# A change to a kernel

A Trainium2 kernel in raw Bass. Each change is traced through the code before it is run; then its result is given, and at the end why.

## The inputs

From the reference program:

~~~python
D_MODEL = 1024
BATCH = 1
SEQ = 256
DEPTH = 1
DEC_BATCH = 8
DEC_SEQ = 8
PAST_LEN = 2048
PAGE_SIZE = 128
D_CONF = D_MODEL
CONF_KERNEL = 31
D_SSM = D_MODEL
SSM_HEAD_DIM = 64
SSM_HEADS = D_SSM // SSM_HEAD_DIM
SSM_GROUPS = 2
SSM_HPG = SSM_HEADS // SSM_GROUPS
SSM_STATE = 128
SSM_CONV = 4
SSD_CHUNK = 128
XBC_DIM = D_SSM + 2 * SSM_GROUPS * SSM_STATE
D_MIX = D_CONF + D_SSM
IN_COLS = 2 * D_CONF + D_SSM + XBC_DIM + SSM_HEADS
MOE_GROUPS = 4
EXPERTS_PER_GROUP = 8
N_EXPERTS = MOE_GROUPS * EXPERTS_PER_GROUP
TOP_K_INNER = 2
D_EXPERT = D_MODEL // 2
EPS = 1e-6
kernel_name = 'hymba_conformer_ssd_hmoe_step'
~~~

The reference program's inputs, by name, type and shape:

~~~text
x_prompt: float32 [1, 256, 1024]
x_sample: float32 [8, 8, 1024]
state_conf_conv: float32 [1, 8, 30, 1024]
state_ssm_conv: float32 [1, 8, 3, 1536]
state_ssm: float32 [1, 8, 16, 64, 128]
ln_mix: float32 [1, 1024]
w_in: float32 [1, 1024, 4624]
conf_dw_w: float32 [1, 31, 1024]
conf_dw_b: float32 [1, 1024]
conf_ln_g: float32 [1, 1024]
conf_ln_b: float32 [1, 1024]
ssm_conv_w: float32 [1, 4, 1536]
ssm_conv_b: float32 [1, 1536]
ssm_dt_bias: float32 [1, 16]
ssm_a_log: float32 [1, 16]
ssm_d: float32 [1, 16]
ssm_norm_g: float32 [1, 1024]
w_out: float32 [1, 2048, 1024]
ln_ffn: float32 [1, 1024]
router_group_w: float32 [1, 1024, 4]
router_group_b: float32 [1, 4]
router_expert_w: float32 [1, 4, 1024, 8]
router_expert_b: float32 [1, 4, 8]
expert_w_gate: float32 [1, 32, 1024, 512]
expert_w_up: float32 [1, 32, 1024, 512]
expert_w_down: float32 [1, 32, 512, 1024]
ln_final: float32 [1024]
~~~

## The kernel

This version passes the check below. Parts that the changes do not touch are left out, as marked.

~~~python
from contextlib import ExitStack
import concourse.bass as bass
from concourse import mybir
ALU = mybir.AluOpType
ACT = mybir.ActivationFunctionType
AX = mybir.AxisListType
F32 = mybir.dt.float32
I32 = mybir.dt.int32
P = 128
D = 1024
KD = D // P
TP = 256
NB, TB = 8, 8
TS = NB * TB
T = TP + TS
TILES = [(0, 128), (128, 128), (256, 64)]
NC = D // P
KW = 31
HIST = KW - 1
SW = 4
SH = SW - 1
H, HD, NS, G = 16, 64, 128, 2
XBC = D + 2 * G * NS
XC_N = XBC // P
C_UA, C_UB, C_Z, C_X, C_DT = 0, D, 2 * D, 3 * D, 3 * D + XBC
SEQ_W = HIST + TB
U_W = HIST + TP + NB * SEQ_W
XSEQ_W = SH + TB
X_W = SH + TP + NB * XSEQ_W
EPS = 1e-6
NE, EG, NG = 32, 8, 4
FE = 512
CAP = 64
MAXPASS = T // CAP
NC_POOL = 6
BIG = 8192.0
R = 6
UNIT = 4096
UNITS = ["ub0", "ua0", "ub1", "ua1", "x0", "x1", "x2", "z0", "z1", "o0", "o1", "o2", "o3"]
N_MIX = len(UNITS)
R_DWB, R_LNG, R_LNB, R_NG, N_PAR = KW, KW + 1, KW + 2, KW + 3, KW + 4
def bank_jobs():
    jobs = [(("xt", r, q), "dve") for r in range(3) for q in range(2)]
    for c in range(NC):
        jobs += [(("in", "b", c), "act")]
        if c == 0:
            jobs += [(("par",), "act"), (("spar",), "act")]
            jobs += [(("cst", h, q), "act") for h in range(2) for q in range(2)]
        jobs += [(("in", "a", c), "act")]
    jobs += [(("in", "dt", 0), "act")]
    for c in range(XC_N):
        jobs += [(("in", "x", c), "act")]
        if c == 0:
            jobs += [(("dtT",), "act")]
        if c == 1:
            jobs += [(("ut", q), "act") for q in range(2)] + [(("us", q), "act") for q in range(2)]
    for c in range(NC):
        jobs += [(("in", "z", c), "act")]
        if c == 1:
            jobs += [(("xtail", q), "act") for q in range(3)] + [(("xs", q), "act") for q in range(3)]
    jobs += [(("mean",), "dve")]
    for r in range(3):
        jobs += [(("xT", r, q), "dve") for q in range(2)] + [(("bT", r), "dve")]
        jobs += [(("acum", r), "dve"), (("cb", r), "dve")]
        jobs += [(("seg", r, q), "dve") for q in range(4)]
        if r == 0:
            jobs += [(("var",), "act")]
        if r > 0:
            jobs += [(("eb", r, q), "act") for q in range(2 if r < 2 else 1)]
        if r == 1:
            jobs += [(("hpT", q), "act") for q in range(2)]
        if r == 1:
            jobs += [(("yo", q), "dve") for q in range(2)]
        if r < 2:
            jobs += [((kind, r, q), "act" if r == 0 else "dve") for kind in ("yd", "st") for q in range(2)]
    jobs += [(("yds",), "dve")]
    jobs += [(("h0T", 0, q), "act") for q in range(2)]
    for c in range(NC):
        if c + 1 < NC:
            jobs += [(("h0T", c + 1, q), "act") for q in range(2)]
        jobs += [(("sts", c, q), "dve") for q in range(2)]
        jobs += [(("yos", c), "dve")]
    jobs += [(("rms",), "act")]
    jobs += [(("rms1",), "act")]
    jobs += [(("out", r, q), "dve") for r in range(2) for q in range(2)] + [(("outs",), "dve")]
    jobs += [(("h2", r, q), "dve") for r in range(3) for q in range(2)]
    jobs += [(("lg",), "dve"), (("rank",), "dve"), (("slots",), "dve")]
    return jobs
JOBS = bank_jobs()
J = {name: n for n, (name, _) in enumerate(JOBS)}
RANK = {}
# ... lines 92 to 94 left out
def build(nc, A, O):
    hn_dram = nc.dram_tensor("hn_scratch", (T, D), F32).ap()
    ye_dram = nc.dram_tensor("ye_scratch", (T * 4, D // 2), F32).ap()
    with ExitStack() as ctx:
        def sb(name, shape, dt=F32):
            return ctx.enter_context(nc.sbuf_tensor(name, shape, dt))
        sems = {}
        def S(name):
            if name not in sems:
                sems[name] = ctx.enter_context(nc.semaphore("s_" + name))
            return sems[name]
        bank = [ctx.enter_context(nc.psum_tensor(f"bank{i}", [P, 512], F32)) for i in range(8)]
        ring = sb("ring", [P, R, UNIT])
# ... lines 108 to 112 left out
        vv = sb("vv", [P, NC, T])
# ... lines 114 to 120 left out
        before = sb("before", [P, P])
# ... lines 122 to 175 left out
        gat = [t[0:CAP, D:2 * D] for t in (yf, vf)]
        last_gate = rb[:, 0:UNIT]
        xgt = [ra[:, 2560 + 512 * b:3072 + 512 * b].rearrange("p (k s) -> p k s", k=KD) for b in range(2)]
        hidt = [ra[:, 3584 + 256 * b:3840 + 256 * b].rearrange("p (k s) -> p k s", k=4) for b in range(2)]
        sil = [zf[0:CAP, 512 * b:512 * b + 512] for b in range(2)]
        hid = [zf[0:CAP, 1024 + 512 * b:1536 + 512 * b] for b in range(2)]
        yo = [yf[:, 512 * b:512 * b + 512] for b in range(2)]
# ... lines 183 to 186 left out
        def moe(n):
            at[0] += n
            assert at[0] <= NC * U_W + KD * T
            return ra[:, at[0] - n:at[0]]
# ... lines 191 to 201 left out
        cnt, wsl = moe(NE), moe(NE + 1)
        gidx = moe(NE + 2).bitcast(I32)
        sidx = moe(NE + 1).bitcast(I32)
        gcur = [moe(1).bitcast(I32) for _ in range(2)]
        scur = [moe(1).bitcast(I32) for _ in range(2)]
        mcount = moe(1).bitcast(I32)
        sel0 = r3(moe(3 * CAP))
        wait_word = moe(6)
        M_SSUM, M_G1, M_M1, M_M2, M_E, M_R, M_W1, M_W2, M_S1, M_S2, M_T = range(11)
        def toks(r):
            return slice(TILES[r][0], TILES[r][0] + TILES[r][1])
        def bc(ap, shape):
            return ap.to_broadcast(shape)
        def wait(eng, sem, value):
            if isinstance(value, int) and value <= 0:
                return
            eng.wait_ge(sem, value)
        def wait_apart(eng, sem, value):
            eng.wait_ge(S("ident"), 1)
            eng.wait_ge(sem, value)
        filled = S("filled")
        free = {"act": S("act_read"), "dve": S("dve_read")}
        def take(pe, *name):
            n = J[name]
            if n >= 8:
                pe.wait_ge(free[JOBS[n - 8][1]], RANK[n - 8] + 1)
            return bank[n % 8]
        def got(eng, *name):
            eng.wait_ge(filled, J[name] + 1)
            return bank[J[name] % 8]
        def read_of(name):
            n = J[name]
            return free[JOBS[n][1]], RANK[n] + 1
        def after_read(eng, *name):
            eng.wait_ge(*read_of(name))
        ring_in = [S(f"ring_in{s}") for s in range(R)]
        def landed(eng, unit):
            n = UNITS.index(unit)
            eng.wait_ge(ring_in[n % R], 16 * (n // R + 1))
            return ring[:, n % R, :]
        slot_pre = [len([n for n in range(N_MIX) if n % R == s]) for s in range(R)]
        u_slot = [(N_MIX + m) % R for m in range(R)]
        ctx.enter_context(nc.allow_non_contiguous_dma(reason="small parameters and state rows"))
        block = ctx.enter_context(nc.Block())
        w_in = A["w_in"][0].rearrange("(p k) c -> p k c", k=KD)
        w_out = A["w_out"][0].rearrange("(c p) n -> p c n", p=P)
        def expert_src(m, e):
            w = [A["expert_w_gate"], A["expert_w_up"], A["expert_w_down"]][m % 3]
            v = w[0, bass.ds(e, 1)].rearrange("e a b -> (e a) b")
            return v.rearrange("(p k) f -> p (k f)", p=P)
        @block.sync
        def _(sp_):
            def load_x(r, sem):
                t0, n = TILES[r]
                src = A["x_prompt"][0, t0:t0 + n, :] if r < 2 else A["x_sample"].rearrange("b t d -> (b t) d")
                sp_.dma_start(xt[0:n, r, :], src).then_inc(sem, 16)
            for r in range(3):
                load_x(r, S(f"x_in{r}"))
            sp_.dma_start(lnmix[:, :], A["ln_mix"].rearrange("a (p k) -> (a p) k", k=KD)).then_inc(S("mix_in"), 16)
            last = {"ub0": ("in", "a", 3), "ua0": ("in", "a", 3), "ub1": ("in", "a", 7), "ua1": ("in", "a", 7),
                    "x0": ("in", "x", 3), "x1": ("in", "x", 7), "x2": ("in", "x", 11),
                    "z0": ("in", "z", 3), "z1": ("in", "z", 7)}
            col = {"ub": C_UB, "ua": C_UA, "x": C_X, "z": C_Z}
            def slot_free(n):
                if n >= R:
                    old = UNITS[n - R]
                    if old == "o3":
                        sp_.wait_ge(filled, J[("outs",)] + 1)
                    elif old[0] == "o":
                        sp_.wait_ge(S("wo_used"), int(old[1]) + 1)
                    else:
                        sp_.wait_ge(filled, J[last[old]] + 1)
            for n, unit in enumerate(UNITS):
                slot_free(n)
                kind, i = unit[:-1], int(unit[-1])
                if kind == "o":
                    dst, src = ring[:, n % R, :].rearrange("p (c n) -> p c n", c=4), w_out[:, 4 * i:4 * i + 4, :]
                else:
                    c0 = col[kind] + 512 * i
                    dst, src = ring[:, n % R, :].rearrange("p (k c) -> p k c", k=KD), w_in[:, :, c0:c0 + 512]
                sp_.dma_start(dst, src).then_inc(ring_in[n % R], 16)
                if n == 1:
                    ld = lambda dst, src: sp_.dma_start(dst, src).then_inc(S("par_in"), 16)
                    ld(pst[0:KW, :], A["conf_dw_w"][0])
                    for row, name in ((R_DWB, "conf_dw_b"), (R_LNG, "conf_ln_g"), (R_LNB, "conf_ln_b"),
                                      (R_NG, "ssm_norm_g")):
                        ld(pst[row:row + 1, :], A[name])
                    ld(sst[0:SW, :], A["ssm_conv_w"][0])
                    ld(sst[SW:SW + 1, :], A["ssm_conv_b"])
                    ld(sstate, A["state_ssm_conv"][0].rearrange("b t c -> (b t) c"))
                    for h in range(2):
                        ld(cstate[h], A["state_conf_conv"][0, 4 * h:4 * h + 4].rearrange("b t c -> (b t) c"))
            def first_expert_unit(m):
                slot_free(N_MIX + m)
                sp_.dma_start(ring[:, u_slot[m], :], expert_src(m, m // 3)).then_inc(ring_in[u_slot[m]], 16)
            pair = lambda t, c: t[0, :, 2 * c:2 * c + 2].rearrange("b h p n -> (h p) b n")
            for c in range(NC):
                if c % 4 == 0:
                    slot_free(N_MIX + c // 4)
                sp_.dma_start(h0[c], pair(A["state_ssm"], c)).then_inc(S(f"h0_in{c}"), 16)
            sp_.wait_ge(S("hp_done"), 1)
            sp_.dma_start(O["new_ssm_prompt"][0, 0].rearrange("(c h) p n -> (h p) c n", c=NC), hp)\
                .then_inc(S("hp_out"), 16)
            for c in range(NC):
                sp_.wait_ge(S("h0_new"), c + 1)
                sp_.dma_start(pair(O["new_ssm_sample"], c), h0[c]).then_inc(S(f"h0_out{c // 4}"), 16)
                if c == 5:
                    sp_.wait_ge(S("h0_out0"), 64)
                    first_expert_unit(0)
            sp_.wait_ge(filled, J[("sts", NC - 1, 1)] + 1)
            for r in range(3):
                load_x(r, S("x_again"))
            sp_.wait_ge(S("h0_out1"), 64)
            first_expert_unit(1)
            sp_.wait_ge(S("y_done"), 1)
            sp_.dma_start(last_gate, expert_src(0, NE - 1)).then_inc(S("last_gate_in"), 16)
            for m in range(2, R):
                first_expert_unit(m)
            def expert_unit(i, m):
                b = m // 3
                sp_.wait_ge(S("gu_done") if m % 3 < 2 else S("dn_done"), 2 * i + b - 1)
                sp_.dma_start(ring[:, u_slot[m], :], expert_src(m, 2 * i + b)).then_inc(ring_in[u_slot[m]], 16)
            with sp_.Fori(1, NE // 2 - 1) as i:
                for m in range(R):
                    expert_unit(i, m)
            for m in (0, 1, 2, 4, 5):
                expert_unit(NE // 2 - 1, m)
            sp_.wait_ge(S("count_ready"), 1)
            over = sp_.value_load(mcount[0:1, 0:1], min_val=0, max_val=T)
            with sp_.If(over > CAP):
                sp_.wait_ge(S("dn_done"), NE)
                with sp_.Fori(0, MAXPASS - 1) as q:
                    with sp_.Fori(0, NE) as e:
                        sp_.wait_ge(S("sl_next"), q * NE + e + 1)
                        for m in range(3):
                            sp_.dma_start(ring[:, m, :], expert_src(m, e)).then_inc(S("sl_w"), 16)
            sp_.wait_ge(S("ye_all"), 1)
            sp_.wait_ge(S("dn_done"), NE)
            ye_tok = ye_dram.rearrange("(t c) n -> t (c n)", c=4)
            for r, (t0, n) in enumerate(TILES):
                sp_.dma_start(ring[0:n, r, 0:2 * D], ye_tok[t0:t0 + n, :]).then_inc(S(f"ye_in{r}"), 16)
            for r, (t0, n) in enumerate(TILES):
                sp_.wait_ge(S("y_final"), r + 1)
                dst = O["y_prompt"][0, t0:t0 + n, :] if r < 2 else O["y_sample"].rearrange("b t d -> (b t) d")
                sp_.dma_start(dst, xt[0:n, r, :]).then_inc(S("y_out"), 16)
            sp_.wait_ge(S("y_out"), 48)
            sp_.wait_ge(S("hp_out"), 16)
        @block.gpsimd
        def _(pool):
            own = [0]
            def link(ins):
                own[0] += 1
                ins.then_inc(S("pool_own"), 1)
                pool.wait_ge(S("pool_own"), own[0])
# ... lines 356 to 448 left out
            link(pool.memset(halfrow[CAP:P, :], 2 * BIG + 1))
            pool.memset(gidx, int(BIG))
            pool.memset(sidx, int(2 * BIG)).then_inc(S("rconst"), 1)
            pool.wait_ge(filled, J[("outs",)] + 1)
            link(pool.memset(gat[1], 0.0))
            pool.wait_ge(S("rinv"), 1)
            for r, (t0, n) in enumerate(TILES):
                pool.tensor_tensor(hn[0:n, r, :], xt[0:n, r, :], bc(rst[0:n, 3 + r:4 + r], [n, D]), ALU.mult)\
                    .then_inc(S("hn"), 1)
            pool.wait_ge(S("hn_out"), 48)
            pool.wait_ge(S("idx"), 1)
            def carry_wait(w):
                pool.tensor_tensor(wait_word[:, w:w + 1], halfrow, halfrow, ALU.add)
            def gather_dma(b):
                pool.indirect_dma_start(gat[b], None, hn_dram[:, :],
                                        bass.IndirectOffsetOnAxis(ap=gcur[b][0:CAP, 0:1], axis=0),
                                        bounds_check=T - 1, oob_is_err=False).then_inc(S(f"gath{b}"), 16)
            def scatter_dma(b, sem):
                pool.indirect_dma_start(ye_dram[:, :], bass.IndirectOffsetOnAxis(ap=scur[b][:, 0:1], axis=0),
                                        yo[b], None, bounds_check=4 * T - 1, oob_is_err=False)\
                    .then_inc(sem, 16)
            pool.tensor_copy(gcur[1], gidx[:, 1:2]).then_inc(S("cur"), 1)
            pool.wait_ge(S("cur"), 1)
            gather_dma(1)
            def expert(i, b):
                e = 2 * i + b
                pool.wait_ge(S("xg_T"), e + 1)
                pool.tensor_copy(gcur[b], gidx[:, bass.ds(e + 2, 1)])
                wait(pool, S(f"scat{b}"), 16 * i)
                pool.tensor_copy(scur[b], sidx[:, bass.ds(e, 1)]).then_inc(S("cur"), 1)
                pool.wait_ge(S("cur"), e + 2)
                carry_wait(0)
                gather_dma(b)
                pool.wait_ge(S("yo"), e + 1)
                carry_wait(1)
                scatter_dma(b, S(f"scat{b}"))
            for b in range(2):
                expert(0, b)
            with pool.Fori(1, NE // 2) as i:
                for b in range(2):
                    expert(i, b)
            pool.wait_ge(S("gath0"), 16 * (NE // 2))
            pool.wait_ge(S("gath1"), 16 * (NE // 2 + 1))
            for b in range(2):
                pool.wait_ge(S(f"scat{b}"), 16 * NE // 2)
            over = pool.value_load(mcount[0:1, 0:1], min_val=0, max_val=T)
            with pool.If(over > CAP):
                pool.memset(gat[0], 0.0).then_inc(S("sl_next"), 1)
                with pool.Fori(0, MAXPASS - 1) as q:
                    pool.wait_ge(S("sl_idx"), q + 1)
                    carry_wait(2)
                    with pool.Fori(0, NE) as e:
                        n = q * NE + e
                        pool.tensor_copy(gcur[0], gidx[:, bass.ds(e, 1)]).then_inc(S("sl_cur"), 1)
                        pool.tensor_copy(scur[0], sidx[:, bass.ds(e, 1)]).then_inc(S("sl_cur"), 1)
                        pool.wait_ge(S("sl_cur"), 2 * n + 2)
                        carry_wait(3)
                        pool.indirect_dma_start(gat[0], None, hn_dram[:, :],
                                                bass.IndirectOffsetOnAxis(ap=gcur[0][0:CAP, 0:1], axis=0),
                                                bounds_check=T - 1, oob_is_err=False).then_inc(S("sl_g"), 16)
                        pool.wait_ge(S("sl_y"), n + 1)
                        carry_wait(4)
                        scatter_dma(0, S("sl_sc"))
                        pool.wait_ge(S("sl_sc"), 16 * (n + 1))
                        carry_wait(5)
                        pool.memset(gcur[1], 0).then_inc(S("sl_next"), 1)
            pool.memset(gat[0], 0.0).then_inc(S("ye_all"), 1)
        @block.tensor
        def _(pe):
            pe.wait_ge(S("ident"), 1)
            for r, (t0, n) in enumerate(TILES):
                pe.wait_ge(S("xn"), r + 1)
                for q in range(2):
# ... lines 522 to 525 left out
            pe.wait_ge(*read_of(("xt", 2, 1)))
            def project(name, unit, c):
                pt = take(pe, *name)
                if unit is None:
                    w, m = wdt, H
                else:
                    w, m = landed(pe, unit).rearrange("p (k c) -> p k c", k=KD)[:, :, P * c:P * c + P], P
                for k in range(KD):
                    ins = pe.matmul(pt[0:m, 0:T], w[:, k, :], ht[:, k, :], start=k == 0, stop=k == KD - 1)
                ins.then_inc(filled, 1)
# ... lines 536 to 693 left out
            def states_T(c):
                pe.wait_ge(S(f"h0_in{c}"), 16)
                for q in range(2):
                    pt = take(pe, "h0T", c, q)
                    for k in range(4):
                        ins = pe.transpose(pt[:, P * k:P * k + P], h0[c][:, 4 * q + k, :], ident[:, :])
                    ins.then_inc(filled, 1)
# ... lines 701 to 719 left out
            def out_rows(c, r, q):
                w = landed(pe, f"o{c // 4}").rearrange("p (c n) -> p c n", c=4)[:, c % 4, 512 * q:512 * q + 512]
                mix = vv[:, c, toks(r)] if c < NC else yt[:, c - NC, toks(r)]
                dst = ob[2 * r + q][:, :] if r < 2 else ob[4][64 * q:64 * q + 64, :]
                return pe.matmul(dst, mix, w, start=c == 0, stop=c == 2 * NC - 1)
            def gated_norm():
                pe.wait_ge(S("ysq"), 1)
                for g, name in enumerate(("rms", "rms1")):
                    pt = take(pe, name)
                    for k in range(4):
                        ins = pe.matmul(pt[:, 0:T], ones[:, :], sq[:, 4 * g + k, :], start=k == 0, stop=k == 3)
                    ins.then_inc(filled, 1)
# ... lines 732 to 772 left out
            def slot_values(pt):
                for n_, (r, w) in enumerate([(r, w) for r in range(3) for w in range(2)]):
                    n = TILES[r][1]
                    ins = pe.matmul(pt[:, 0:3 * NE], osel[0:n, r, w, :],
                                    val[w][0:n, r, :, :].rearrange("p c e -> p (c e)"), start=n_ == 0, stop=n_ == 5)
                return ins
            pe.wait_ge(S("osel"), 1)
            slot_values(take(pe, "slots")).then_inc(filled, 1)
            after_read(pe, "slots")
            pe.wait_ge(free["act"], len([1 for _, who in JOBS if who == "act"]))
            def tokens_T(b):
                for k in range(KD):
                    ins = pe.transpose(bank[2 + b][:, CAP * k:CAP * k + CAP], gat[b][:, k:D:KD], ident[0:CAP, 0:CAP])
                return ins
            def carry_wait(b):
                pe.transpose(bank[2 + b][:, 0:P], ident[:, :], ident[:, :])
            def gate_up(b, wg, wu):
                for k in range(KD):
                    st = dict(start=k == 0, stop=k == KD - 1)
                    pe.matmul(bank[b][0:CAP, :], xgt[b][:, k, :], wg[:, FE * k:FE * k + FE], **st)
                    ins = pe.matmul(bank[b][CAP:P, :], xgt[b][:, k, :], wu[:, FE * k:FE * k + FE], **st)
                return ins
            def hidden_T(b):
                for k in range(4):
                    ins = pe.transpose(bank[4 + b][:, CAP * k:CAP * k + CAP], hid[b][:, k:FE:4], ident[0:CAP, 0:CAP])
                return ins
            def down(b, wd):
                for k in range(4):
                    for q in range(2):
                        ins = pe.matmul(bank[6 + b][CAP * q:CAP * q + CAP, :], hidt[b][:, k, :],
                                        wd[:, D * k + 512 * q:D * k + 512 * q + 512], start=k == 0, stop=k == 3)
                return ins
            pe.wait_ge(S("sel0"), 1)
            pe.wait_ge(S("hn"), 3)
            for r, (t0, n) in enumerate(TILES):
                for q in range(2):
                    ins = pe.matmul(bank[2][CAP * q:CAP * q + CAP, :], sel0[0:n, r, :], hn[0:n, r, 512 * q:512 * q + 512],
                                    start=r == 0, stop=r == 2)
            ins.then_inc(S("picked"), 1)
            pe.wait_ge(S("first_rows"), 1)
            tokens_T(0).then_inc(S("xg_T"), 1)
            def expert(i, b, last=False):
                e = 2 * i + b
                m = [u_slot[3 * b + j] for j in range(3)]
                gate = last_gate if last else ring[:, m[0], :]
                if last:
                    pe.wait_ge(S("last_gate_in"), 16)
                else:
                    pe.wait_ge(ring_in[m[0]], 16 * (slot_pre[m[0]] + 1) + 16 * i)
                pe.wait_ge(ring_in[m[1]], 16 * (slot_pre[m[1]] + 1) + 16 * i)
                pe.wait_ge(S("xgt"), e + 1)
                wait(pe, S("hid"), e - 1)
                gate_up(b, gate, ring[:, m[1], :]).then_inc(S("gu_done"), 1)
                pe.wait_ge(S(f"gath{1 - b}"), 16 * (i + 1))
                wait(pe, S("xgt"), e)
                carry_wait(1 - b)
                tokens_T(1 - b).then_inc(S("xg_T"), 1)
                wait_apart(pe, S("hid"), e + 1)
                wait(pe, S("hidt"), e - 1)
                hidden_T(b).then_inc(S("hid_T"), 1)
                pe.wait_ge(ring_in[m[2]], 16 * (slot_pre[m[2]] + 1) + 16 * i)
                pe.wait_ge(S("hidt"), e + 1)
                wait(pe, S("yo"), e - 1)
                down(b, ring[:, m[2], :]).then_inc(S("dn_done"), 1)
            for b in range(2):
                expert(0, b)
            with pe.Fori(1, NE // 2 - 1) as i:
                for b in range(2):
                    expert(i, b)
            for b in range(2):
                expert(NE // 2 - 1, b, last=b == 1)
            over = pe.value_load(mcount[0:1, 0:1], min_val=0, max_val=T)
            with pe.If(over > CAP):
                pe.wait_ge(S("xgt"), NE + 1)
                pe.wait_ge(S("yo"), NE)
                with pe.Fori(0, MAXPASS - 1) as q:
                    pe.wait_ge(S("sl_osel"), q + 1)
                    slot_values(bank[0]).then_inc(S("sl_slots"), 1)
                    wait_apart(pe, S("sl_idx"), q + 1)
                    with pe.Fori(0, NE) as e:
                        n = q * NE + e
                        pe.wait_ge(S("sl_g"), 16 * (n + 1))
                        carry_wait(0)
                        tokens_T(0).then_inc(S("sl_xT"), 1)
                        pe.wait_ge(S("sl_x"), n + 1)
                        pe.wait_ge(S("sl_w"), 48 * (n + 1))
                        gate_up(0, ring[:, 0, :], ring[:, 1, :]).then_inc(S("sl_gu"), 1)
                        wait_apart(pe, S("sl_hid"), n + 1)
                        hidden_T(0).then_inc(S("sl_hT"), 1)
                        pe.wait_ge(S("sl_hidt"), n + 1)
                        down(0, ring[:, 2, :]).then_inc(S("sl_dn"), 1)
        @block.scalar
        def _(act):
            act.wait_ge(S("eps"), 1)
            for r, (t0, n) in enumerate(TILES):
                act.wait_ge(S(f"x_in{r}"), 16)
                act.activation(yf[0:n, D:2 * D], xt[0:n, r, :], ACT.Square, accum_out=ssq[0:n, r:r + 1])\
# ... lines 870 to 913 left out
            def rows_out(dst, pt, q):
                act.activation(dst[:, 512 * q:512 * q + 512], pt[0:dst.shape[0], :], ACT.Copy)\
                    .then_inc(free["act"], 1)
# ... lines 917 to 1010 left out
            act.activation(sq, yt[:, :, :], ACT.Square).then_inc(S("ysq"), 1)
            for g, name in enumerate(("rms", "rms1")):
                pt = got(act, name)
                act.activation(rs[:, g, :], pt[:, 0:T], ACT.Sqrt, scale=1.0 / (D // G), bias=ssq[:, 7:8])\
                    .then_inc(free["act"], 1)
            for r, (t0, n) in enumerate(TILES):
                act.wait_ge(S("x2"), r + 1)
                act.activation(xcf[0:n, 0:D], xt[0:n, r, :], ACT.Square, accum_out=ssq[0:n, r:r + 1])\
                    .then_inc(S("sq2"), 1)
                act.wait_ge(S("sq2"), r + 1)
            act.activation(rst[:, 0:3], ssq[:, 0:3], ACT.Sqrt, scale=1.0 / D, bias=ssq[:, 7:8]).then_inc(S("rt2"), 1)
            act.dma_start(gfin, A["ln_final"].rearrange("(a d) -> a d", a=1).to_broadcast([P, D])).then_inc(S("gfin_in"), 16)
            for r, (t0, n) in enumerate(TILES):
                act.wait_ge(S("hn"), r + 1)
                act.dma_start(hn_dram[t0:t0 + n, :], hn[0:n, r, :]).then_inc(S("hn_out"), 16)
            act.wait_ge(S("g_in"), 1)
            act.activation(sg4[:, :, :], sg4[:, :, :], ACT.Exp).then_inc(S("g_exp"), 1)
            act.wait_ge(S("e_in"), 1)
            act.activation(cols[:, M_E, :], cols[:, M_T, :], ACT.Exp).then_inc(S("e_exp"), 1)
            def expert(i, b):
                e = 2 * i + b
                act.wait_ge(S("gu_done"), e + 1)
                wait(act, S("hid"), e - 1)
                act.activation(sil[b], bank[b][0:CAP, :], ACT.Silu).then_inc(S("sil"), 1)
                act.wait_ge(S("hid_T"), e + 1)
                wait(act, S("dn_done"), e - 1)
                act.activation(hidt[b], bank[4 + b][:, 0:4 * CAP].rearrange("p (k s) -> p k s", k=4), ACT.Copy)\
                    .then_inc(S("hidt"), 1)
            for b in range(2):
                expert(0, b)
            with act.Fori(1, NE // 2) as i:
                for b in range(2):
                    expert(i, b)
            over = act.value_load(mcount[0:1, 0:1], min_val=0, max_val=T)
            with act.If(over > CAP):
                with act.Fori(0, MAXPASS - 1) as q:
                    with act.Fori(0, NE) as e:
                        n = q * NE + e
                        act.wait_ge(S("sl_gu"), n + 1)
                        act.activation(sil[0], bank[0][0:CAP, :], ACT.Silu).then_inc(S("sl_sil"), 1)
                        act.wait_ge(S("sl_hT"), n + 1)
                        act.activation(hidt[0], bank[4][:, 0:4 * CAP].rearrange("p (k s) -> p k s", k=4), ACT.Copy)\
                            .then_inc(S("sl_hidt"), 1)
            for r, (t0, n) in enumerate(TILES):
                act.wait_ge(S("x3"), r + 1)
                act.activation(yf[0:n, D:2 * D], xt[0:n, r, :], ACT.Square, accum_out=ssq[0:n, r:r + 1])\
# ... lines 1057 to 1063 left out
        def _(dve):
            own = [0]
            def link(ins):
                own[0] += 1
                ins.then_inc(S("dve_own"), 1)
                dve.wait_ge(S("dve_own"), own[0])
# ... lines 1070 to 1073 left out
            link(dve.reciprocal(rst[:, 3:6], rst[:, 0:3]))
            for r, (t0, n) in enumerate(TILES):
                dve.tensor_scalar(xt[0:n, r, :], xt[0:n, r, :], rst[0:n, 3 + r:4 + r], None, ALU.mult)\
                    .then_inc(S("xn"), 1)
            dve.wait_ge(S("mix_in"), 16)
# ... lines 1079 to 1084 left out
            def conv(src, dst, w, bias_row, taps, chunks, ready, sem, step):
                n = 0
                for c0 in range(0, chunks, 2):
                    ready(c0 + 1)
                    for k in range(taps):
                        for c in (c0, c0 + 1):
# ... lines 1091 to 1094 left out
                            else:
                                dve.wait_ge(step, n if k == taps - 1 and c > c0 else n - 1)
                                ins = stt(o, v, w[:, c, k:k + 1], o, ALU.mult, ALU.add)
                            if k < taps - 1:
# ... lines 1099 to 1113 left out
            def conv_seqs(src, dst, w, bias_row, taps, chunks, sem, step):
                n = 0
                for k in range(taps):
                    for c in chunks:
# ... lines 1118 to 1121 left out
                        else:
                            dve.wait_ge(step, n - len(chunks) + 1)
                            ins = stt(o, v, w[:, c, k:k + 1], o, ALU.mult, ALU.add)
                        ins.then_inc(step, 1)
# ... lines 1126 to 1149 left out
            for r, (t0, n) in enumerate(TILES):
# ... lines 1151 to 1158 left out
                pt = got(dve, "acum", r)
                dve.tensor_scalar(na[0:n, :], pt[0:n, 0:2 * H], -1.0, None, ALU.mult).then_inc(free["dve"], 1)
                pt = got(dve, "cb", r)
                tt_(cbm[0:n, :, 0:n], pt[0:n, 0:2 * P].rearrange("p (g i) -> p g i", g=G)[:, :, 0:n],
# ... lines 1163 to 1270 left out
            def col(n):
                return cols[:, n, :]
            def wide(n, w):
                return bc(cols[:, n, :].unsqueeze(2), [P, 3, w])
            def first_max(vals, w, mx, out, desc, tmp_):
                link(dve.tensor_reduce(col(mx), vals, AX.X, ALU.max))
                link(tt_(tmp_, vals, wide(mx, w), ALU.is_equal))
                link(tt_(tmp_, tmp_, bc(desc.unsqueeze(1), [P, 3, w]), ALU.mult))
                link(dve.tensor_reduce(col(M_T), tmp_, AX.X, ALU.max))
                link(tt_(out, tmp_, wide(M_T, w), ALU.is_equal))
# ... lines 1281 to 1315 left out
            for ee, m in ((e1, M_S1), (e2, M_S2)):
                link(tt_(t32, ee, pos, ALU.mult))
                link(dve.tensor_reduce(col(m), t32, AX.X, ALU.add))
            for w, (ee, mw) in enumerate(((e1, M_W1), (e2, M_W2))):
                link(dve.tensor_scalar(col(M_T), tokid.unsqueeze(1)[:, 0, :], -BIG, None, ALU.add))
                tt_(val[w][:, :, 0, :], ee, wide(M_T, NE), ALU.mult)
                link(dve.tensor_scalar(col(M_E), tokid, 2.0, float(w) - BIG, ALU.mult, ALU.add))
                tt_(val[w][:, :, 1, :], ee, wide(M_E, NE), ALU.mult)
                link(tt_(val[w][:, :, 2, :], ee, wide(mw, NE), ALU.mult))
            def slot_select():
                for r in range(3):
                    for w, m in enumerate((M_S1, M_S2)):
                        ins = dve.tensor_scalar(osel[:, r, w, :], slotno, cols[:, m, r:r + 1], None, ALU.is_equal)
                return ins
            def slot_indices(pt):
                dve.tensor_scalar(gidx[:, 0:NE], pt[:, 0:NE], BIG, None, ALU.add)
                dve.tensor_scalar(sidx[:, 0:NE], pt[:, NE:2 * NE], 2.0, halfrow, ALU.mult, ALU.add)
                return dve.tensor_copy(wsl[:, 0:NE], pt[:, 2 * NE:3 * NE])
            slot_select().then_inc(S("osel"), 1)
            dve.wait_ge(S("osel"), 1)
            for r in range(3):
                ins = dve.tensor_scalar(sel0[:, r, :], osel[:, r, 0, 0:CAP], e1[:, r, 0:1], None, ALU.mult)
            link(ins)
            for r in range(3):
# ... lines 1340 to 1343 left out
            dve.sem_inc(S("idx"), 1)
            def tokens(b):
                return tt_(xgt[b], bank[2 + b][:, :].rearrange("p (k s) -> p k s", k=KD),
                           bc(lnffn[:, :].unsqueeze(2), [P, KD, CAP]), ALU.mult)
            dve.wait_ge(S("picked"), 1)
            for q in range(2):
                ins = dve.tensor_copy(gat[0][:, 512 * q:512 * q + 512], bank[2][CAP * q:CAP * q + CAP, :])
            ins.then_inc(S("first_rows"), 1)
            dve.wait_ge(S("xg_T"), 1)
            tokens(0).then_inc(S("xgt"), 1)
            def expert(i, b):
                e = 2 * i + b
                dve.wait_ge(S("sil"), e + 1)
                wait(dve, S("hid_T"), e - 1)
                tt_(hid[b], sil[b], bank[b][CAP:P, :], ALU.mult).then_inc(S("hid"), 1)
                dve.wait_ge(S("xg_T"), e + 2)
                wait(dve, S("gu_done"), e)
                tokens(1 - b).then_inc(S("xgt"), 1)
                dve.wait_ge(S("dn_done"), e + 1)
                wait(dve, S(f"scat{b}"), 16 * i)
                dve.tensor_scalar(yo[b], bank[6 + b][:, :], wsl[:, bass.ds(e, 1)], None, ALU.mult)\
                    .then_inc(S("yo"), 1)
            for b in range(2):
                expert(0, b)
            with dve.Fori(1, NE // 2) as i:
                for b in range(2):
                    expert(i, b)
            over = dve.value_load(mcount[0:1, 0:1], min_val=0, max_val=T)
            with dve.If(over > CAP):
                dve.wait_ge(S("scat0"), 16 * NE // 2)
                with dve.Fori(0, MAXPASS - 1) as q:
                    dve.wait_ge(S("sl_next"), q * NE + 1)
                    for m in (M_S1, M_S2):
                        ins = dve.tensor_scalar(col(m), col(m), -float(CAP), None, ALU.add)
                    ins.then_inc(S("sl_own"), 1)
                    dve.wait_ge(S("sl_own"), q + 1)
                    slot_select().then_inc(S("sl_osel"), 1)
                    dve.wait_ge(S("sl_slots"), q + 1)
                    slot_indices(bank[0]).then_inc(S("sl_idx"), 1)
                    wait_apart(dve, S("sl_idx"), q + 1)
                    with dve.Fori(0, NE) as e:
                        n = q * NE + e
                        dve.wait_ge(S("sl_xT"), n + 1)
                        tokens(0).then_inc(S("sl_x"), 1)
                        dve.wait_ge(S("sl_sil"), n + 1)
                        tt_(hid[0], sil[0], bank[0][CAP:P, :], ALU.mult).then_inc(S("sl_hid"), 1)
                        dve.wait_ge(S("sl_dn"), n + 1)
                        dve.tensor_scalar(yo[0], bank[6][:, :], wsl[:, bass.ds(e, 1)], None, ALU.mult)\
                            .then_inc(S("sl_y"), 1)
            def add_experts(r):
                n = TILES[r][1]
                dve.wait_ge(S(f"ye_in{r}"), 16)
                link(tt_(xt[0:n, r, :], xt[0:n, r, :], ring[0:n, r, 0:D], ALU.add))
                tt_(xt[0:n, r, :], xt[0:n, r, :], ring[0:n, r, D:2 * D], ALU.add).then_inc(S("x3"), 1)
            def final_norm(r):
                n = TILES[r][1]
                dve.wait_ge(S("rt3"), r + 1)
                link(dve.reciprocal(rst[:, 3 + r:4 + r], rst[:, r:r + 1]))
                stt(xt[0:n, r, :], xt[0:n, r, :], rst[0:n, 3 + r:4 + r], gfin[0:n, :], ALU.mult, ALU.mult)\
                    .then_inc(S("y_final"), 1)
# ... lines 1404 to 1410 left out
_INS = ["x_prompt", "x_sample", "state_conf_conv", "state_ssm_conv", "state_ssm", "ln_mix", "w_in", "conf_dw_w",
# ... lines 1412 to 1414 left out
_OUTS = [("y_prompt", (1, TP, D)), ("y_sample", (NB, TB, D)), ("new_conf_conv_prompt", (1, 1, HIST, D)),
# ... lines 1416 to 1418 left out
def kernel(**inputs):
# ... lines 1420 to 1424 left out
    for name in _INS:
        a = _np.ascontiguousarray(inputs[name])
        arrays[f"in_{name}"] = a
        ins[name] = nc.dram_tensor(f"in_{name}", a.shape, mybir.dt.from_np(a.dtype), kind="ExternalInput").ap()
    for name, shape in _OUTS:
        outs[name] = nc.dram_tensor(f"out_{name}", shape, F32, kind="ExternalOutput").ap()
# ... lines 1431 to 1434 left out
~~~

## The check

Each version is built for the chip and then run in the instruction-level simulator with its race detector on. The run must end, and the outputs must be finite and agree with the reference within bounds. A version can fail by a data race, a semaphore race, a deadlock, NaN or inf, wrong values, a read of memory that it has not written, or a refusal by the build. The simulator fills memory that was never written with NaN and refuses most reads of bytes that still belong to an earlier tile.

## Change 1, to the kernel above

~~~diff
--- before.py
+++ after.py
@@ -38,6 +38,15 @@
 UNIT = 4096
 UNITS = ["ub0", "ua0", "ub1", "ua1", "x0", "x1", "x2", "z0", "z1", "o0", "o1", "o2", "o3"]
 N_MIX = len(UNITS)
+def expert_units():
+    units = []
+    for e in range(NE):
+        units += [(0, e), (1, e)]
+        if e:
+            units += [(2, e - 1)]
+    return units + [(2, NE - 1)]
+EXPERT = expert_units()
+E_AT = {unit: j for j, unit in enumerate(EXPERT)}
 R_DWB, R_LNG, R_LNB, R_NG, N_PAR = KW, KW + 1, KW + 2, KW + 3, KW + 4
 def bank_jobs():
     jobs = [(("xt", r, q), "dve") for r in range(3) for q in range(2)]
@@ -239,15 +248,21 @@
             n = UNITS.index(unit)
             eng.wait_ge(ring_in[n % R], 16 * (n // R + 1))
             return ring[:, n % R, :]
-        slot_pre = [len([n for n in range(N_MIX) if n % R == s]) for s in range(R)]
-        u_slot = [(N_MIX + m) % R for m in range(R)]
+        e_slot = [ring[:, (N_MIX + m) % R, :] for m in range(2)] + [last_gate]
+        e_slot += [ring[:, (N_MIX + m) % R, :] for m in range(2, R)]
+        n_slot = len(e_slot)
+        expert_in = [S(f"expert_in{s}") for s in range(n_slot)]
+        def expert_landed(eng, m, e):
+            j = E_AT[m, e]
+            eng.wait_ge(expert_in[j % n_slot], 16 * (j // n_slot + 1))
+            return e_slot[j % n_slot]
         ctx.enter_context(nc.allow_non_contiguous_dma(reason="small parameters and state rows"))
         block = ctx.enter_context(nc.Block())
         w_in = A["w_in"][0].rearrange("(p k) c -> p k c", k=KD)
         w_out = A["w_out"][0].rearrange("(c p) n -> p c n", p=P)
         def expert_src(m, e):
             w = [A["expert_w_gate"], A["expert_w_up"], A["expert_w_down"]][m % 3]
-            v = w[0, bass.ds(e, 1)].rearrange("e a b -> (e a) b")
+            v = w[0, e] if isinstance(e, int) else w[0, bass.ds(e, 1)].rearrange("e a b -> (e a) b")
             return v.rearrange("(p k) f -> p (k f)", p=P)
         @block.sync
         def _(sp_):
@@ -291,9 +306,8 @@
                     ld(sstate, A["state_ssm_conv"][0].rearrange("b t c -> (b t) c"))
                     for h in range(2):
                         ld(cstate[h], A["state_conf_conv"][0, 4 * h:4 * h + 4].rearrange("b t c -> (b t) c"))
-            def first_expert_unit(m):
-                slot_free(N_MIX + m)
-                sp_.dma_start(ring[:, u_slot[m], :], expert_src(m, m // 3)).then_inc(ring_in[u_slot[m]], 16)
+            def load_expert(j):
+                sp_.dma_start(e_slot[j % n_slot], expert_src(*EXPERT[j])).then_inc(expert_in[j % n_slot], 16)
             pair = lambda t, c: t[0, :, 2 * c:2 * c + 2].rearrange("b h p n -> (h p) b n")
             for c in range(NC):
                 if c % 4 == 0:
@@ -307,25 +321,24 @@
                 sp_.dma_start(pair(O["new_ssm_sample"], c), h0[c]).then_inc(S(f"h0_out{c // 4}"), 16)
                 if c == 5:
                     sp_.wait_ge(S("h0_out0"), 64)
-                    first_expert_unit(0)
+                    load_expert(0)
             sp_.wait_ge(filled, J[("sts", NC - 1, 1)] + 1)
             for r in range(3):
                 load_x(r, S("x_again"))
             sp_.wait_ge(S("h0_out1"), 64)
-            first_expert_unit(1)
+            load_expert(1)
             sp_.wait_ge(S("y_done"), 1)
-            sp_.dma_start(last_gate, expert_src(0, NE - 1)).then_inc(S("last_gate_in"), 16)
+            load_expert(2)
             for m in range(2, R):
-                first_expert_unit(m)
-            def expert_unit(i, m):
-                b = m // 3
-                sp_.wait_ge(S("gu_done") if m % 3 < 2 else S("dn_done"), 2 * i + b - 1)
-                sp_.dma_start(ring[:, u_slot[m], :], expert_src(m, 2 * i + b)).then_inc(ring_in[u_slot[m]], 16)
-            with sp_.Fori(1, NE // 2 - 1) as i:
-                for m in range(R):
-                    expert_unit(i, m)
-            for m in (0, 1, 2, 4, 5):
-                expert_unit(NE // 2 - 1, m)
+                slot_free(N_MIX + m)
+                load_expert(m + 1)
+            for j in range(n_slot, len(EXPERT)):
+                m, e = EXPERT[j - n_slot]
+                if m < 2:
+                    sp_.wait_ge(S("gu_done"), e + 1)
+                else:
+                    sp_.wait_ge(S("dn_done"), e + 1)
+                load_expert(j)
             sp_.wait_ge(S("count_ready"), 1)
             over = sp_.value_load(mcount[0:1, 0:1], min_val=0, max_val=T)
             with sp_.If(over > CAP):
@@ -459,36 +472,28 @@
             pool.wait_ge(S("idx"), 1)
             def carry_wait(w):
                 pool.tensor_tensor(wait_word[:, w:w + 1], halfrow, halfrow, ALU.add)
-            def gather_dma(b):
-                pool.indirect_dma_start(gat[b], None, hn_dram[:, :],
-                                        bass.IndirectOffsetOnAxis(ap=gcur[b][0:CAP, 0:1], axis=0),
-                                        bounds_check=T - 1, oob_is_err=False).then_inc(S(f"gath{b}"), 16)
             def scatter_dma(b, sem):
                 pool.indirect_dma_start(ye_dram[:, :], bass.IndirectOffsetOnAxis(ap=scur[b][:, 0:1], axis=0),
                                         yo[b], None, bounds_check=4 * T - 1, oob_is_err=False)\
                     .then_inc(sem, 16)
-            pool.tensor_copy(gcur[1], gidx[:, 1:2]).then_inc(S("cur"), 1)
-            pool.wait_ge(S("cur"), 1)
-            gather_dma(1)
-            def expert(i, b):
-                e = 2 * i + b
-                pool.wait_ge(S("xg_T"), e + 1)
-                pool.tensor_copy(gcur[b], gidx[:, bass.ds(e + 2, 1)])
-                wait(pool, S(f"scat{b}"), 16 * i)
-                pool.tensor_copy(scur[b], sidx[:, bass.ds(e, 1)]).then_inc(S("cur"), 1)
-                pool.wait_ge(S("cur"), e + 2)
-                carry_wait(0)
-                gather_dma(b)
-                pool.wait_ge(S("yo"), e + 1)
-                carry_wait(1)
-                scatter_dma(b, S(f"scat{b}"))
-            for b in range(2):
-                expert(0, b)
-            with pool.Fori(1, NE // 2) as i:
-                for b in range(2):
-                    expert(i, b)
-            pool.wait_ge(S("gath0"), 16 * (NE // 2))
-            pool.wait_ge(S("gath1"), 16 * (NE // 2 + 1))
+            def gather(e):
+                pool.indirect_dma_start(gat[e % 2], None, hn_dram[:, :],
+                                        bass.IndirectOffsetOnAxis(ap=gidx[0:CAP, e:e + 1], axis=0),
+                                        bounds_check=T - 1, oob_is_err=False).then_inc(S(f"gath{e % 2}"), 16)
+            def scatter(e):
+                pool.indirect_dma_start(ye_dram[:, :], bass.IndirectOffsetOnAxis(ap=sidx[:, e:e + 1], axis=0),
+                                        yo[e % 2], None, bounds_check=4 * T - 1, oob_is_err=False)\
+                    .then_inc(S(f"scat{e % 2}"), 16)
+            gather(1)
+            for e in range(NE + 2):
+                if e + 2 < NE:
+                    pool.wait_ge(S("xg_T"), e + 1)
+                    gather(e + 2)
+                if e >= 2:
+                    pool.wait_ge(S("yo"), e - 1)
+                    scatter(e - 2)
+            pool.wait_ge(S("gath0"), 16 * (NE // 2 - 1))
+            pool.wait_ge(S("gath1"), 16 * (NE // 2))
             for b in range(2):
                 pool.wait_ge(S(f"scat{b}"), 16 * NE // 2)
             over = pool.value_load(mcount[0:1, 0:1], min_val=0, max_val=T)
@@ -811,39 +816,31 @@
             ins.then_inc(S("picked"), 1)
             pe.wait_ge(S("first_rows"), 1)
             tokens_T(0).then_inc(S("xg_T"), 1)
-            def expert(i, b, last=False):
-                e = 2 * i + b
-                m = [u_slot[3 * b + j] for j in range(3)]
-                gate = last_gate if last else ring[:, m[0], :]
-                if last:
-                    pe.wait_ge(S("last_gate_in"), 16)
-                else:
-                    pe.wait_ge(ring_in[m[0]], 16 * (slot_pre[m[0]] + 1) + 16 * i)
-                pe.wait_ge(ring_in[m[1]], 16 * (slot_pre[m[1]] + 1) + 16 * i)
+            for e in range(NE):
+                b = e % 2
+                gate, up = expert_landed(pe, 0, e), expert_landed(pe, 1, e)
                 pe.wait_ge(S("xgt"), e + 1)
                 wait(pe, S("hid"), e - 1)
-                gate_up(b, gate, ring[:, m[1], :]).then_inc(S("gu_done"), 1)
-                pe.wait_ge(S(f"gath{1 - b}"), 16 * (i + 1))
-                wait(pe, S("xgt"), e)
-                carry_wait(1 - b)
-                tokens_T(1 - b).then_inc(S("xg_T"), 1)
-                wait_apart(pe, S("hid"), e + 1)
+                gate_up(b, gate, up).then_inc(S("gu_done"), 1)
+                if e + 1 < NE:
+                    pe.wait_ge(S(f"gath{1 - b}"), 16 * ((e + 2) // 2))
+                    wait(pe, S("xgt"), e)
+                    tokens_T(1 - b).then_inc(S("xg_T"), 1)
+                if e:
+                    w_down = expert_landed(pe, 2, e - 1)
+                    pe.wait_ge(S("hidt"), e)
+                    wait(pe, S("yo"), e - 2)
+                    down(1 - b, w_down).then_inc(S("dn_done"), 1)
+                pe.wait_ge(S("hid"), e + 1)
                 wait(pe, S("hidt"), e - 1)
                 hidden_T(b).then_inc(S("hid_T"), 1)
-                pe.wait_ge(ring_in[m[2]], 16 * (slot_pre[m[2]] + 1) + 16 * i)
-                pe.wait_ge(S("hidt"), e + 1)
-                wait(pe, S("yo"), e - 1)
-                down(b, ring[:, m[2], :]).then_inc(S("dn_done"), 1)
-            for b in range(2):
-                expert(0, b)
-            with pe.Fori(1, NE // 2 - 1) as i:
-                for b in range(2):
-                    expert(i, b)
-            for b in range(2):
-                expert(NE // 2 - 1, b, last=b == 1)
+            w_down = expert_landed(pe, 2, NE - 1)
+            pe.wait_ge(S("hidt"), NE)
+            pe.wait_ge(S("yo"), NE - 2)
+            down(1, w_down).then_inc(S("dn_done"), 1)
             over = pe.value_load(mcount[0:1, 0:1], min_val=0, max_val=T)
             with pe.If(over > CAP):
-                pe.wait_ge(S("xgt"), NE + 1)
+                pe.wait_ge(S("xgt"), NE)
                 pe.wait_ge(S("yo"), NE)
                 with pe.Fori(0, MAXPASS - 1) as q:
                     pe.wait_ge(S("sl_osel"), q + 1)
@@ -1027,8 +1024,8 @@
             act.activation(sg4[:, :, :], sg4[:, :, :], ACT.Exp).then_inc(S("g_exp"), 1)
             act.wait_ge(S("e_in"), 1)
             act.activation(cols[:, M_E, :], cols[:, M_T, :], ACT.Exp).then_inc(S("e_exp"), 1)
-            def expert(i, b):
-                e = 2 * i + b
+            for e in range(NE):
+                b = e % 2
                 act.wait_ge(S("gu_done"), e + 1)
                 wait(act, S("hid"), e - 1)
                 act.activation(sil[b], bank[b][0:CAP, :], ACT.Silu).then_inc(S("sil"), 1)
@@ -1036,11 +1033,6 @@
                 wait(act, S("dn_done"), e - 1)
                 act.activation(hidt[b], bank[4 + b][:, 0:4 * CAP].rearrange("p (k s) -> p k s", k=4), ACT.Copy)\
                     .then_inc(S("hidt"), 1)
-            for b in range(2):
-                expert(0, b)
-            with act.Fori(1, NE // 2) as i:
-                for b in range(2):
-                    expert(i, b)
             over = act.value_load(mcount[0:1, 0:1], min_val=0, max_val=T)
             with act.If(over > CAP):
                 with act.Fori(0, MAXPASS - 1) as q:
@@ -1351,23 +1343,23 @@
             ins.then_inc(S("first_rows"), 1)
             dve.wait_ge(S("xg_T"), 1)
             tokens(0).then_inc(S("xgt"), 1)
-            def expert(i, b):
-                e = 2 * i + b
+            def weigh(e):
+                b = e % 2
+                dve.wait_ge(S("dn_done"), e + 1)
+                wait(dve, S(f"scat{b}"), 16 * (e // 2))
+                dve.tensor_scalar(yo[b], bank[6 + b][:, :], wsl[:, e:e + 1], None, ALU.mult).then_inc(S("yo"), 1)
+            for e in range(NE):
+                b = e % 2
                 dve.wait_ge(S("sil"), e + 1)
                 wait(dve, S("hid_T"), e - 1)
                 tt_(hid[b], sil[b], bank[b][CAP:P, :], ALU.mult).then_inc(S("hid"), 1)
-                dve.wait_ge(S("xg_T"), e + 2)
-                wait(dve, S("gu_done"), e)
-                tokens(1 - b).then_inc(S("xgt"), 1)
-                dve.wait_ge(S("dn_done"), e + 1)
-                wait(dve, S(f"scat{b}"), 16 * i)
-                dve.tensor_scalar(yo[b], bank[6 + b][:, :], wsl[:, bass.ds(e, 1)], None, ALU.mult)\
-                    .then_inc(S("yo"), 1)
-            for b in range(2):
-                expert(0, b)
-            with dve.Fori(1, NE // 2) as i:
-                for b in range(2):
-                    expert(i, b)
+                if e + 1 < NE:
+                    dve.wait_ge(S("xg_T"), e + 2)
+                    wait(dve, S("gu_done"), e)
+                    tokens(1 - b).then_inc(S("xgt"), 1)
+                if e:
+                    weigh(e - 1)
+            weigh(NE - 1)
             over = dve.value_load(mcount[0:1, 0:1], min_val=0, max_val=T)
             with dve.If(over > CAP):
                 dve.wait_ge(S("scat0"), 16 * NE // 2)
~~~

### Trace

1. Diff in order.
 - Module level: `EXPERT` (96 units) and `E_AT`.
 - `e_slot` (seven weight slots, one of them `last_gate`), semaphores `expert_in0..6`, and `expert_landed`, replacing `slot_pre`/`u_slot`. `expert_src` takes an int `e`.
 - Sync: `load_expert(j)` replaces `first_expert_unit`, `expert_unit` and the Fori.
 - Pool: `gather(e)`/`scatter(e)` read `gidx`/`sidx` directly; `cur` and the `carry_wait` calls of the main loop go; scatter is delayed by two trips; totals are `gath0` 240 and `gath1` 256.
 - PE: unrolled; `down` of e-1 comes between `tokens_T` of e+1 and `hidden_T` of e; the `xgt` total becomes NE.
 - ACT: unrolled, same waits.
 - DVE: `weigh(e-1)` runs one trip late; the last `tokens` is dropped.

2. Unit order. `expert_units` gives (0,0),(1,0),(0,1),(1,1),(2,0),(0,2),(1,2),(2,1),..., then (0,31),(1,31),(2,30),(2,31). That is 64+31+1 = 96. `NE` is defined above it. PE asks for gate/up of e, then down of e-1: exactly this order.

3. Slots. (13+m)%6 gives ring 1 and 2 for j=0,1, then `last_gate` for j=2, then ring 3,4,5,0 for j=3..6. The load loop calls `slot_free(N_MIX + m)` with `load_expert(m + 1)`: m=2 guards 15, whose old unit is UNITS[9]="o0" in ring 3, and j=3 is ring 3. m=5 guards 18, old "o3", ring 0, and j=6 is ring 0. Guards and destinations match.

4. Are j=0 and j=1 still guarded without their `slot_free`? Ring 1 holds h0 chunks 0..3, before which `slot_free(13)` was issued on the same queue; `wait_ge(S("h0_out0"), 64)` covers the four stores out of it. Ring 2 is likewise covered by `h0_out1` at 64. The dropped waits were repeats.

5. Is `last_gate` free for the whole loop? The passing code loaded it after `y_done` and kept it live until expert 31, so no other tensor could use `rb[:, 0:UNIT]` in that span. The new first load has the same `y_done` wait.

6. Reuse of slots. j=7 waits for EXPERT[0]=(0,0): `gu_done` >= 1. j=9 goes to `last_gate` after (0,1): `gu_done` >= 2. j=11 waits for (2,0): `dn_done` >= 1. j=95 waits for EXPERT[88]. For e >= 1 the triple (0,e),(1,e),(2,e-1) starts at 3e-1, so 88 falls at e=29, offset 2: (2,28), `dn_done` >= 29. Each wait covers the last reader of the old bytes.

7. Can two DMAs blur one `expert_in` count? Load j is issued only after PE used j-7, and PE had waited for its full increment. So the counts 16*(j//7+1) are separated. All 96 units are waited for by PE, so ring is quiet when `ye_in` loads begin after `dn_done` NE.

8. Gathers. Pool waits `idx`, then gathers 1. At e it waits `xg_T` >= e+1, meaning `tokens_T` of e has read `gat[e%2]`, and gathers e+2. PE at e=0 waits `gath1` >= 16 (gather 1); e=1 `gath0` >= 16 (gather 2); e=2 `gath1` >= 32 (gather 3); e=30 `gath1` >= 256 (gather 31). Even gathers 2..30 number 15, so 240; odd 1..31 number 16, so 256. Both final waits can be met.

9. Are the indices ready when the DMA reads them? `gidx` and `sidx` are written by DVE and announced by `idx`; the removed Pool copies read them under the same wait. Their rewrite in the overflow pass waits `sl_next`, which Pool raises only after the totals of `gath0/1` and `scat0/1`. The last lines before `idx` are partly left out, but the wait chain is unchanged. `gcur`/`scur` are still written before use in the overflow branch.

10. Without `carry_wait`, is a DMA still behind its wait? Each wait sits directly before the DMA on the same issuing sequencer; the DMA page says semaphore waits happen there before dispatch. The initial gather of the passing code stood likewise directly after its wait.

11. Scatters. Trip e=2 waits `yo` >= 1, scatter 0; e=33 waits `yo` >= 32, scatter 31. `weigh(2)` waits `scat0` >= 16 before overwriting `yo[0]`; `weigh(31)` waits `scat1` >= 240. One scatter per semaphore is in flight, and 16 each give 256.

12. PE banks at trip e.
 - `gate_up` writes bank b after `hid` >= e-1; `hid` of e-2 follows `sil` of e-2, so both readers are done.
 - `tokens_T` of e+1 writes bank 3-b after `xgt` >= e, the tokens of e-1.
 - `down` of e-1 writes bank 7-b after `yo` >= e-2, the weigh of e-3.
 - `hidden_T` writes bank 4+b after `hidt` >= e-1, the copy of e-2.
 No bank is shared between engines without order. ACT and DVE both read bank b, but the second waits `sil`.

13. SBUF buffers. `xgt[1-b]` is rewritten after `gu_done` >= e (`gate_up` of e-1). `hid[b]` waits `hid_T` >= e-1. `hidt[b]` waits `dn_done` >= e-1, the down of e-2, which is the right reader even with the delayed down. `sil[b]` waits `hid` >= e-1.

14. Does the late `down` close a cycle? PE at e needs `hidt` of e-1; ACT needs `hid_T` of e-1 (end of PE trip e-1) and `dn_done` >= e-2 (PE trip e-2). PE's `hidden_T` needs `hid` of e, issued by DVE before it waits in `weigh(e-1)`; DVE reaches it after `weigh(e-2)`, served by PE trip e-1. ACT's `sil` of e follows `hidt` of e-1, needing nothing later.

15. Does Pool's order close one? PE trip e needs gather e+1, in Pool trip e-1. Before it stands scatter e-4 (Pool trip e-2), needing the weigh of e-4 from DVE trip e-3. `weigh(e-1)` needs scatter e-3, which is Pool trip e-1, behind gather e+1 that needs only `tokens_T` of e-1. All point backwards.

16. Ends. At e=31 no tokens work; then `down(1, ...)` waits `hidt` 32 and `yo` 30, bank 7 last read by weigh 29. `xg_T` ends at 32, `xgt` at 32, matching the new wait for NE. Pool's final memset of `gat[0]` comes after `yo` >= 32, hence after tokens of 30 were read. ACT's later write to the same columns waits through `ye_all`, `ye_in` and `x3`.

17. Build. `w[0, e]` is a 2-D AP that fits `(p k) f`; the overflow loop keeps the dynamic form. `gidx[0:CAP, e:e+1]` and `wsl[:, e:e+1]` are one-column operands like those before. Semaphores grow by seven less `cur` and `last_gate_in`. The full count cannot be formed, but five more is small against the 256 on the core, of which some are reserved. No SBUF is added.

18. Forecast: no fault found. The riskiest new access is the rotating reload of `last_gate` and the ring slots, closed by `gu_done`/`dn_done` >= e+1 of EXPERT[j-7]; next is the direct index read, closed by `idx`. Remaining doubt lies in builder behaviour behind the removed carrying instructions.

Verdict before the run: it passes the check (chance of passing: 88 in 100).

### Result

The version passed the check. It also gave the right result on a Trainium2 chip.

## Why change 1 passed

A near version failed with a data race:

~~~text
RaceCondition: Single-core race (core 0)
READ(vv) without proper synchronization with prior op WRITE(vv) that updates s_gath1 to 16, but this READ only waited on s_gath1 >= 0. The prior op is SDMA packets on SWDGE queue 0 (qPoolDynamic) engines 0,1,2,3,4,5,6,7,8,9,10,11,12,13,14,15 (#7 on engine 0).
Prior Instruction I-647 :  PL DMACopy out=[dt.float32@vv_set+1024:[[2560, 64], [1, 1024]]] in=[dt.float32@hn_scratch_set:[[1024, 320], [1, 1024]], dt.int32@region_a_set+6442:[[7280, 64], [1, 1]], R[Pool_val_319_645]] queue=qPoolDynamic mode=Copy oob_is_err=False cce_op=AluOpType.bypass single_packet=False ant_dge_precooked=False  update:S[s_gath1]+=16
[cut]
~~~

From that version to this one:

~~~diff
--- before.py
+++ after.py
@@ -824,5 +824,5 @@
                 gate_up(b, gate, up).then_inc(S("gu_done"), 1)
                 if e + 1 < NE:
-                    pe.wait_ge(S(f"gath{1 - b}"), 16 * ((e + 1) // 2 + b))
+                    pe.wait_ge(S(f"gath{1 - b}"), 16 * ((e + 2) // 2))
                     wait(pe, S("xgt"), e)
                     tokens_T(1 - b).then_inc(S("xg_T"), 1)
~~~

The weak point is the wait in front of `tokens_T(1 - b)`, which reads `gat[1 - b]` for expert e+1. Pool raises one semaphore per parity by 16 for each gather. Odd expert e+1 is gather number (e+2)/2 on `gath1`; even expert e+1 is number (e+1)/2 on `gath0`. `16 * ((e + 2) // 2)` gives both: e=0 waits for 16 on `gath1`, e=1 for 16 on `gath0`, e=2 for 32 on `gath1`, e=30 for 256.

The near version had `16 * ((e + 1) // 2 + b)`, which is 0 at e=0, b=0. PE could then read `gat[1]` while gather 1 was still landing. The message names this pair: the DMACopy into `vv_set+1024` and a READ of `vv` that "only waited on s_gath1 >= 0". At e=1 that formula asks for 32 on `gath0`, reached only by gather 4. Pool issues gather 4 after `xg_T` >= 3, an increment that PE makes only past this wait, so it would also hang (not run).

The rule comes from two places: the message demands a wait reaching the gather's increment, and the Trainium skill's DMA page says data has landed only at the full count. Reuse is held too: gather e+2 waits for `xg_T` >= e+1, so each parity has one gather in flight.

The trace in hindsight. The forecast was right. Step 8 decided it: it gives the waits at e=0, 1, 2 and 30 as 16, 16, 32 and 256, and the recount agrees, as do the totals 240 and 256. 

Step 10 argues only for the Pool DMAs. The PE `carry_wait(1 - b)` and `wait_apart` that were also removed are not argued. Steps 4 and 5 lean on left-out lines for where `h0` and `rb` lie.

The result settles the doubt in step 18 about the removed carrying instructions: the build and race detector accepted their absence, and the chip run gave the right result.

To carry over. When a gather loop with one semaphore per buffer parity is unrolled, number the gathers on each semaphore and compare the consumer's wait with that number at e=0, e=1, e=2 and the last trip; a wait for 0 guards nothing, and one that is too high can hang.
